# A change to a kernel

A Trainium2 kernel in Tile. Each change is traced through the code before it is run; then its result is given, and at the end why.

## The inputs

From the reference program:

~~~python
D_MODEL = 1024
BATCH = 1
SEQ = 256
DEPTH = 2
CTX_LEN = 256
GRID_W = 64
HEAD_DIM = D_MODEL // 16
N_FOURIER_GROUPS = 4
N_NA_HEADS = 4
N_GLA_HEADS = 4
N_GQA_HEADS = 4
N_GQA_KV_HEADS = 2
GQA_GROUP = N_GQA_HEADS // N_GQA_KV_HEADS
GLA_DK = HEAD_DIM // 2
GLA_DV = HEAD_DIM
GLA_GATE_RANK = 16
GLA_TAU = 16.0
GLA_CHUNK = 64
NA_ROWS = 8
NA_COLS = 16
Q_BLOCK = 128
D_FF = 256 * ((8 * D_MODEL // 3 + 255) // 256)
ROPE_THETA = 10000.0
EPS = 1e-6
N_MOD = 9
W_FOURIER = N_FOURIER_GROUPS * HEAD_DIM
W_NA = N_NA_HEADS * HEAD_DIM
W_GLA = N_GLA_HEADS * GLA_DV
W_GQA = N_GQA_HEADS * HEAD_DIM
D_MIX = W_FOURIER + W_NA + W_GLA + W_GQA
D_IN = sum(w for _, w in IN_LAYOUT)
MEM_LEN = 256
ROPE_THETA_2 = 500000.0
MLA_HEADS = 8
MLA_NOPE = 64
MLA_ROPE = 32
MLA_V = 64
MLA_Q_LORA = 384
MLA_KV_LORA = 256
DIFF_HEADS = 8
DIFF_D = 64
DIFF_ROT = DIFF_D // 4
MEM_HEADS = 4
MEM_HD = 128
N_BRANCH = 3
D_FF_2 = 4 * D_MODEL
DEEPNORM_ALPHA = (2 * DEPTH) ** 0.25
LN_EPS = 1e-5
def setup_inputs(seed=0):
    out = dict(first_inputs(seed))
    for name, value in second_inputs(seed + 1).items():
        if name != "x":
            out[name + "_2"] = value
    return out
def setup_inputs(seed=0):
    import zlib
    import numpy as np
    out = dict(_drawn_inputs(seed))
    spreads = {}
    factors = {'na_q_norm': 8.0,
     'na_k_norm': 8.0,
     'na_rpb': 8.0,
     'gla_w_gate_f': 3.041,
     'gla_b_gate_f': 8.0,
     'gla_w_gate_b': 3.152,
     'gla_b_gate_b': 8.0,
     'gla_norm': 3.786,
     'gqa_q_norm': 8.0,
     'gqa_k_norm': 8.0,
     'b_gate_2': 8.0,
     'mla_q_norm_2': 8.0,
     'mla_kv_norm_2': 8.0,
     'diff_subln_2': 8.0}
    for name, (base, spread) in spreads.items():
        noise = np.random.default_rng([zlib.crc32(name.encode()), seed]).standard_normal(out[name].shape)
        drawn = base * np.exp(spread * noise) if base else spread * noise
        out[name] = jnp.asarray(drawn.astype(out[name].dtype))
    for name, factor in factors.items():
        out[name] = (out[name] * factor).astype(out[name].dtype)
    return out
~~~

## The kernel

This version passes the check below. Parts that the changes do not touch are left out, as marked.

~~~python
import math
from contextlib import ExitStack
from itertools import islice
from types import SimpleNamespace
import numpy as np
import concourse.bacc as bacc
import concourse.bass as bass
import concourse.tile as tile
from concourse import mybir
from concourse.bass_utils import run_bass_kernel_spmd
F32 = mybir.dt.float32
F32R = mybir.dt.float32r
I32 = mybir.dt.int32
U8 = mybir.dt.uint8
AF = mybir.ActivationFunctionType
ALU = mybir.AluOpType
AX = mybir.AxisListType
PSUM = bass.MemoryType.PSUM
P = 128
D = 1024
KD = D // P
S = 256
DEPTH = 2
D_FF = 2816
NFF = D_FF // P
D_IN = 2336
N_IN = 7328
D_FF2 = 4096
NFF2 = D_FF2 // P
EPS = 1e-6
LN_EPS = 1e-5
ALPHA = (2 * DEPTH) ** 0.25
OFF = dict(fourier=0, na_q=256, na_k=512, na_v=768, gla_qk=1024, gla_v=1280, gla_r=1536,
           gates=1792, gqa_q=1824, gqa_kv=2080)
OFF2 = dict(c=0, dq=672, dk=1696, dv=2720, mq=3744, gates=4256)
LEVELS = [16, 8, 4, 2]
NMASK = len(LEVELS) + 1
ORDER = [('gla_in', 99), ('na_in', 99), ('na', 99), ('gla', 99), ('gqa_in', 99), ('gate', 99), ('gla_out', 99), ('gqa', 99), ('fourier', 99)]
MIX = (2, 3, 4, 5, 6, 7, 0, 1)
CST = {}
def _cst_layout():
    o = 0
    for name, w in (("ident", 128), ("oD", 128), ("eps", 2), ("hm", 4), ("inv", 4), ("b64", 128), ("one", 1)):
        CST[name] = (o, o + w)
        o += w
    return o
FILL = ((4, 1, ()), (4, 1, ()), (4, 1, ()), (4, 1, ()), (2, 2, ()), (1, 2, (0,)), (0, 1, (1,)), (1, 0, (2,)))
TAIL = 1
NCST = _cst_layout()
FST = {"bcs": (0, 256), "cl": (256, 768), "sl": (768, 1280)}
# ... lines 51 to 55 left out
def build(nc, tc, A, out, tap=None, upto=99):
    tap = tap or (lambda *a: None)
    with ExitStack() as ctx:
        _build(ctx, nc, tc, A, out, tap, upto)
def _build(ctx, nc, tc, A, out, tap, upto):
    act = nc.scalar.activation
    V = nc.vector
    newest = [None]
    def mm(*args, **kw):
        newest[0] = nc.tensor.matmul(*args, **kw)
        return newest[0]
    pool = lambda name, bufs=1, c=ctx, **k: c.enter_context(tc.tile_pool(name=name, bufs=bufs, **k))
    cp = pool("cp")
    wp = pool("wp", 1)
    pp = pool("pp", space=PSUM)
    BANKS = dict(mm=3, s=2, pt=1, po=1, pl=1)
    def PM(name, tag="mm"):
        return pp.tile([P, 512], F32, name=name, tag=tag, bufs=BANKS[tag])
    cst = cp.tile([P, NCST], F32, name="cst")
    first = CST["eps"][1]
    nc.sync.dma_start(out=cst[:, :first], in_=A["cst"][:, :first])
    C = {k: cst[:, a:b] for k, (a, b) in CST.items()}
    eps6, eps5 = C["eps"][:, 0:1], C["eps"][:, 1:2]
    vec2 = cp.tile([P, DEPTH, NV2], F32, name="vec2")
    fst = cp.tile([P, 1280], F32, name="fst")
    nlam = cp.tile([P, DEPTH], F32, name="nlam")
    x_all = cp.tile([P, KD, S], F32, name="x_all")
    xx = [x_all[:, d] for d in range(KD)]
    both = lambda t: t.unsqueeze(1).to_broadcast([P, 2, S])
    r2 = lambda t: t.rearrange("p (a b) -> p a b", b=256)
    r4 = lambda t: t.rearrange("p (a b) -> p a b", b=512)
    WB, HB = 4, 4
    loaded = []
    def raw_panel(srcs, n, new=lambda: wp.tile([P, 1024], F32, name="w", tag="w", bufs=WB)):
        out = []
        for src in srcs:
            kc = src.shape[0] // P
            k0, step = 0, kc
            while k0 < kc:
# ... lines 95 to 98 left out
                w = w[:, : (k1 - k0) * n].rearrange("p (k n) -> p k n", n=n)
                loaded.append(nc.sync.dma_start(out=w, in_=src[k0 * P:k1 * P].rearrange("(k p) n -> p k n", p=P)))
                out.append(w)
                k0 = k1
        return out
    def split(src, hi, lo):
        act(out=hi, in_=src, func=AF.Copy)
        V.tensor_tensor(out=lo, in0=src, in1=hi.bitcast(F32), op=ALU.subtract)
    def biased_split(src, b, hi, lo):
        act(out=hi, in_=src, func=AF.Identity, bias=b)
        V.scalar_tensor_tensor(out=lo, in0=src, scalar=b, in1=hi.bitcast(F32), op0=ALU.add, op1=ALU.subtract)
    WIDE, NARROW, MOVING = 8, 24, 36
    MOVING2 = (4, 12, 16, 20, 24, 28, 32, 40, 44, 48, 52, 56)
    LATE = 28
    def panel(*srcs, off=WIDE):
        n = srcs[0].shape[1]
        hs, ls = [], []
        for w in raw_panel(srcs, n):
            kc = w.shape[1]
            t = wp.tile([P, 2112], F32R, name="whl", tag="whl", bufs=HB)
            h, o = (t[:, a:a + kc * n].rearrange("p (k n) -> p k n", n=n) for a in (off, off + 1024))
            split(w, h, o)
            for k in range(kc):
                hs.append(h[:, k])
                ls.append(o[:, k])
        return hs, ls
    def panel_apart(tp, src):
        tags = iter(("P", "P", "PT", "PT", "P", "PT", "d2", "d2"))
        part = lambda name: tp.tile([P, 512], F32R, name=name, tag=(t := next(tags)), bufs=2 if t == "d2" else 3)
        hs, ls = [], []
        for w in raw_panel([src], 256):
            for i in (0, 2):
                h, o = r2(part("fh")), r2(part("fl"))
                split(w[:, i:i + 2], h, o)
                hs += [h[:, 0], h[:, 1]]
                ls += [o[:, 0], o[:, 1]]
        return hs, ls
    def mm3(ps, terms):
        n = len(terms)
        for i, (lh, ll, rh, rl) in enumerate(terms):
            mm(ps, lh, rh, start=i == 0, stop=False)
            mm(ps, lh, rl, start=False, stop=False)
            mm(ps, ll, rh, start=False, stop=i == n - 1)
    def lin_T(ps, pan, sel, H, c0, c1, step=512):
        ph, pl = pan
        for c in range(c0, c1, step):
            e = min(c1, c + step)
            mm3(ps[:, c - c0:e - c0], [(sel(ph[k]), sel(pl[k]), H[0][k][:, c:e], H[1][k][:, c:e])
                                       for k in range(len(H[0]))])
    def lin_tok(ps, pan, sel, H, t0):
        ph, pl = pan
        mm3(ps, [(H[0][k][:, t0:t0 + P], H[1][k][:, t0:t0 + P], sel(ph[k]), sel(pl[k]))
                 for k in range(len(H[0]))])
    def cols(a, b):
        return lambda x: x[:, a:b]
    order = mybir.DependencyInfo(mybir.DependencyClass.NoSync, mybir.DependencyReason.DATA)
    behind = lambda i, j: tc.add_manual_dep(i.ins, j.ins.name, order, reason="order")
    tables = {"others": [], "load": None}
    def other_table(ins):
        tables["others"].append(ins)
    def ln_exp_table():
        if tables["others"]:
            ld = nc.scalar.preload_act_table_set("natural_log_exp_and_others")
            for i in tables["others"][-4:]:
                tc.add_manual_dep(ld.ins, i.ins.name, order, reason="table set")
            tables["others"], tables["load"] = [], ld
    def ln(**kw):
        i = act(func=AF.Ln, **kw)
        if tables["load"] is not None:
            tc.add_manual_dep(i.ins, tables["load"].ins.name, order, reason="table set")
        return i
    def log_sigmoid(ps, n, m, tp, biases=(0.0,)):
        e = tp.tile([P, 512], F32, name="lse", tag="lse", bufs=2)[:, :n]
        w = n // len(biases)
        for i, b in enumerate(biases):
            o = slice(i * w, i * w + w)
            act(out=e[:, o], in_=ps[:, o], func=AF.Abs, bias=b)
            V.tensor_scalar(out=m[:, o], in0=ps[:, o], scalar1=b, scalar2=0.0, op0=ALU.add, op1=ALU.min)
        act(out=e, in_=e, func=AF.Exp, scale=-1.0)
        ln(out=e, in_=e, bias=1.0)
        V.tensor_tensor(out=m, in0=m, in1=e, op=ALU.subtract)
    def rs_tiles(tp):
        return [tp.tile([P, 512], F32, name=n, tag="rs", bufs=2) for n in ("rsy", "rst")]
    def rstd(p, tiles, eps=EPS):
        n = p.shape[-1]
        y, t = (i[:, :n] for i in tiles)
        ln(out=y, in_=p, bias=eps6 if eps == EPS else eps5)
        act(out=y, in_=y, func=AF.Exp, scale=-0.5)
        act(out=t, in_=y, func=AF.Square)
        V.scalar_tensor_tensor(out=t, in0=p, scalar=eps, in1=t, op0=ALU.add, op1=ALU.mult)
        V.scalar_tensor_tensor(out=t, in0=t, scalar=-3.0, in1=y, op0=ALU.add, op1=ALU.mult)
        return t
    flow = []
    def scores(parts, tp, bias=None, after=None):
# ... lines 193 to 205 left out
        nm = tp.tile([P, 2], F32, name="nm", tag="nm", bufs=6)[:, :m]
        sm = tp.tile([P, 2], F32, name="sm", tag="sm", bufs=6)[:, :m]
        V.tensor_reduce(out=nm, in_=s[:, :o].rearrange("p (m n) -> p m n", m=m), axis=AX.X, op=ALU.max, negate=True)
        p = tp.tile([P, 512], F32, name="p", tag="P", bufs=3)
# ... lines 210 to 212 left out
        V.reciprocal(out=sm, in_=sm)
        return p, sm, n
    def transposed(p, nb, tp, after=None):
        pt = PM("pt", "pt")
        for b in range(nb):
            newest[0] = nc.tensor.transpose(pt[:, b * P:(b + 1) * P], p[:, b * P:(b + 1) * P], C["ident"])
            if b == 0 and after:
                behind(newest[0], after)
        o = tp.tile([P, 512], F32, name="pts", tag="PT", bufs=3)
        act(out=o[:, : nb * P], in_=pt[:, : nb * P], func=AF.Copy)
        return o
    def weights(parts, tp, bias=None):
        p, r, n = scores(parts, tp, bias)
        for j in range(len(parts)):
            w = slice(j * n, j * n + n)
            V.tensor_scalar(out=p[:, w], in0=p[:, w], scalar1=r[:, j:j + 1], scalar2=None, op0=ALU.mult)
        return transposed(p, len(parts) * n // P, tp)
    def mem_keys(panels, M, t0, dst):
        for c, pn in enumerate(panels):
            ps = PM("pmk")
            for j in range(2):
                lin_T(ps[:, j * 256:j * 256 + 256], pn, cols(j * P, j * P + P), M, t0, t0 + 256)
            act(out=dst[:, c * 512:c * 512 + 512], in_=ps, func=AF.Copy)
    def mem_values(l, M, t0, dst):
        for c in range(2):
            pn = panel(A["mem_w_kv_2"][l][:, 512 + c * 256:768 + c * 256], off=MOVING2[2 * l + c])
            ps = PM("pmv")
            for tb in range(2):
                lin_tok(ps[:, tb * 256:tb * 256 + 256], pn, cols(0, 256), M, t0 + tb * P)
            act(out=r2(dst).rearrange("p (t c) n -> p t c n", c=2)[:, :, c], in_=r2(ps), func=AF.Copy)
    c1 = ExitStack()
    bp = c1.enter_context(tc.tile_pool(name="bp", bufs=1))
    z_all = cp.tile([P, KD, S], F32, name="z_all")
    zz = [z_all[:, d] for d in range(KD)]
    seqs = (x_all, z_all)
    axial = bp.tile([P, 512], F32, name="axial")
    vec1 = bp.tile([P, DEPTH, NV1], F32, name="vec1")
    nc.gpsimd.dma_start(out=vec1, in_=A["vec1"])
    bmod = bp.tile([P, DEPTH, 72], F32, name="bmod")
    nc.gpsimd.dma_start(out=bmod, in_=A["b_mod"])
    wg = bp.tile([P, DEPTH, 2, P], F32, name="wg")
    masks = bp.tile([P, NMASK, 32], U8, name="masks")
    cc = bp.tile([P, KD, 2], F32, name="cc")
# ... lines 256 to 259 left out
    mp = c1.enter_context(tc.tile_pool(name="mp", bufs=1))
    sc = mp.tile([P, 256], F32, name="sc", tag="SQ", bufs=1).rearrange("p (k n) -> p k n", n=32)
    V.memset(sc, 0.0)
    other_table(act(out=sc[:, :, 2:4], in_=cc, func=AF.Tanh, scale=0.5))
    V.scalar_tensor_tensor(out=cc, in0=sc[:, :, 2:4], scalar=1.0, in1=cc, op0=ALU.add, op1=ALU.mult)
    V.memset(sc[:, :, 2:4], 0.0)
    act(out=sc[:, :, 0:2], in_=cc, func=AF.Copy, scale=0.5)
    gv = bp.tile([P, DEPTH, NV1], F32, name="gv")
    V.tensor_scalar(out=gv, in0=vec1, scalar1=-0.5, scalar2=None, op0=ALU.mult)
    V.tensor_scalar(out=gv[:, :, 0:1], in0=gv[:, :, 0:1], scalar1=0.125, scalar2=None, op0=ALU.mult)
    V.tensor_scalar(out=gv[:, :, 2:3], in0=gv[:, :, 2:3], scalar1=0.125, scalar2=None, op0=ALU.mult)
    mods = [bp.tile([P, 72, 2], F32, name=f"mod{l}") for l in range(DEPTH)]
    def mod_panels(js, **kw):
        for j in js:
# ... lines 274 to 278 left out
            rows = mp.tile([P, 256], F32, name="mrow", tag="rpb", bufs=2)
# ... lines 280 to 282 left out
                nc.tensor.transpose(pt[:, b * P:(b + 1) * P], rows[:, b * P:(b + 1) * P], C["ident"])
# ... lines 284 to 291 left out
        V.tensor_tensor(out=m, in0=m, in1=bmod[:, l, a:b].unsqueeze(2).to_broadcast([P, b - a, 2]), op=ALU.add)
# ... lines 293 to 301 left out
    def mvec(l, i, d, s):
        return mods[l][:, 8 * i + d, s:s + 1]
    slab = lambda name, dt=F32: mp.tile([P, 512], dt, name=name, tag="slab", bufs=10)
    gslab = lambda name, dt=F32: mp.tile([P, 512], dt, name=name, tag="gslab", bufs=10)
    nslab = lambda name, dt=F32: mp.tile([P, 512], dt, name=name, tag="nslab", bufs=3)
    tmp = lambda name="t": mp.tile([P, 512], F32, name=name, tag="tmp", bufs=3)
    def mixing_constants(after):
        loads = []
        for t, n in ((cst[:, first:], A["cst"][:, first:]), (vec2, A["vec2"]), (wg, A["wg"]), (fst, A["fst"]),
                     (axial, A["axial"])):
            loads.append(nc.sync.dma_start(out=t, in_=n))
        mi = mp.tile([P, 512], I32, name="mi", tag="tmp", bufs=3)[:, : NMASK * 32].rearrange("p (m t) -> p m t", t=32)
        loads.append(nc.sync.dma_start(out=mi, in_=A["masks"]))
        V.tensor_copy(out=masks, in_=mi)
        for i in loads:
            behind(i, after)
    def gather(acc, sq, dp):
        if dp == 0:
            V.tensor_tensor(out=acc, in0=sq[:, :S], in1=sq[:, S:], op=ALU.add)
        elif dp < 3:
            for j in range(2):
                V.tensor_tensor(out=acc, in0=acc, in1=sq[:, j * S:j * S + S], op=ALU.add)
    def gathered(ps, acc, sq, dp):
        for i, src in enumerate([acc] if dp == 2 else [sq[:, :S], sq[:, S:]]):
            mm(ps[:, :S], C["oD"], src, start=dp == 2, stop=i == 1)
    class Norm:
        def __init__(self, l, ish, isc, ahead, late=False):
            self.args = l, ish, isc
            self.ahead, self.late = ahead, late
            self.ps, self.t, self.H, self.first = {}, None, ([], []), []
        def first_panel(self):
            self.first.append(panel_apart(mp, self.ahead[0]))
        def add(self, dp, *ss):
            for s in ss:
                if self.t is None:
                    self.t = rs_tiles(mp)
                sq = tmp("sq")
                acc = self.t[1][:, s * S:s * S + S]
                act(out=r2(sq), in_=seqs[s][:, 2 * dp:2 * dp + 2], func=AF.Square)
                gather(acc, sq, dp)
                if dp >= 2:
                    if dp == 2:
                        self.ps[s] = PM("pn", ("pl", "pt")[s])
                    gathered(self.ps[s], acc, sq, dp)
        def finish(self, s):
            if not self.first:
                self.first_panel()
            y = self.rstd(s)
            self.apply(s, y)
            if s == 0:
                self.first += [panel(w, off=WIDE if self.late else NARROW) for w in self.ahead[1:]]
        def rstd(self, s):
            if s == 0:
                ln_exp_table()
            return rstd(self.ps[s][:, :S], [i[:, s * S:s * S + S] for i in self.t])
        def place(self):
            if not self.H[0]:
                o = LATE if self.late else 0
                self.h, self.l = ([r4(mp.tile([P, 1088], F32R, name=n, tag=n, bufs=4)[:, o:o + 1024]) for _ in range(4)]
                                  for n in ("hh", "hl"))
                for i, ts in enumerate((self.h, self.l)):
                    self.H[i].extend(t[:, j] for t in ts for j in range(2))
# ... lines 364 to 381 left out
    def residual(l, i, d, ps, s):
        V.scalar_tensor_tensor(out=seqs[s][:, d], in0=ps, scalar=mvec(l, i, d, s), in1=seqs[s][:, d], op0=ALU.mult,
                               op1=ALU.add)
    def project(l, i, src, G, nseq, norm=None, side=None, order=None):
        held = []
# ... lines 387 to 421 left out
    def ffn(l, n, H, first, igate, nseq, norm, side=None, step=256):
        w1, w3, w2 = (A[f"ffn{n}_w{i}"][l] for i in (1, 3, 2))
        n = nseq * S
        G = ([], [])
        def hidden(c0, c1, step=512):
            for c in range(c0, c1, 2):
# ... lines 428 to 438 left out
                for j in range(2):
                    u = us[j]
                    th = tmp("th")
                    other_table(act(out=th[:, :n], in_=u[:, :n], func=AF.Tanh, scale=0.5))
                    V.scalar_tensor_tensor(out=th[:, :n], in0=th[:, :n], scalar=1.0, in1=u[:, :n], op0=ALU.add,
# ... lines 444 to 448 left out
                    gh, gl = (t[:, o:o + n] for t in (gslab("gh", F32R), slab("gl", F32R)))
                    split(th[:, :n], gh, gl)
                    G[0].append(gh)
                    G[1].append(gl)
# ... lines 453 to 458 left out
                    norm if g1 == NFF else None, side)
    def headnorm(raw, n, gain, dst, tiles=None, tag="po", apart=None):
        parts = [(slice(64 * j, 64 * j + 64), t) for j, t in enumerate(apart)] if apart else [(slice(0, P), dst)]
        if raw is not None:
            for r, d in parts:
                act(out=d[r], in_=raw[r], func=AF.Copy)
        sq, *tiles = tiles or [tmp("sqh"), *rs_tiles(mp)]
        sq = sq[:, :n]
        act(out=sq, in_=raw if apart else dst, func=AF.Square)
        def rest():
            pq = PM("phn", tag)
            after = newest[0]
            behind(mm(pq[:, :n], C["b64"], sq, start=True, stop=True), after)
            y = rstd(pq[:, :n], tiles)
            for r, d in parts:
                V.scalar_tensor_tensor(out=d[r], in0=d[r], scalar=gain[r], in1=y[r], op0=ALU.mult, op1=ALU.mult)
        return rest
    def heads_apart(*ts):
        for j, t in enumerate(ts):
            nc.gpsimd.memset(t[64 - 64 * j:128 - 64 * j], 0.0)
        return ts
    def mixing(l, H, first, last, side=None):
        W = A["w_in"][l]
        nT = 256 if last else 512
        zq = not last
        def wpan(name, n=256):
            if side:
                side()
            if name == "gla_qk":
                return first[0]
            wide = name in ("na_k", "gqa_kv") or not last
            return panel(W[:, OFF[name]:OFF[name] + n], off=MOVING if name in ("gla_v", "na_v") else WIDE if wide else NARROW)
        T = SimpleNamespace()
        MX = ([None] * KD, [None] * KD)
        def new_out(new, *ks):
            for k in ks:
                o = LATE if last else 0
                MX[0][k], MX[1][k] = (new(n, F32R)[:, o:o + nT] for n in ("mh", "ml"))
        def put(k, w, src):
            split(src, MX[0][k][:, w], MX[1][k][:, w])
        def gla_in():
            pan = wpan("gla_qk")
# ... lines 501 to 519 left out
            BC = []
# ... lines 521 to 528 left out
                        V.tensor_tensor_scan(out=a[:, o:o + 256], data0=C["one"].to_broadcast([P, 256]), data1=e[:, o:o + 256], initial=0.0,
                                             op0=ALU.mult, op1=ALU.add)
                    else:
                        V.tensor_tensor_scan(out=a[:, o:o + 256][:, ::-1], data0=C["one"].to_broadcast([P, 256]), data1=e[:, o:o + 256][:, ::-1],
                                             initial=0.0, op0=ALU.mult, op1=ALU.add)
# ... lines 534 to 546 left out
        def gla():
            gq, gk, bb, cc_ = T.gla
            gla_v = T.gla_v
            TAU = 1.0 / 16.0
            kz = mp.tile([P, 2, 256], F32, name="kz", tag="d2", bufs=2)
# ... lines 552 to 558 left out
                    nc.tensor.transpose(pt[:, (2 * dr + b) * P:(2 * dr + b + 1) * P], kz[:, dr, b * P:(b + 1) * P], C["ident"])
# ... lines 560 to 577 left out
            for s in range(nT // 256):
                o = 256 * s
                bs, cs, qs, ks = (t[:, o:o + 256] for t in (bb, cc_, gq, gk))
                qh = mp.tile([P, 4, 256], F32, name="qh", tag="qh", bufs=1)
                for h in range(4):
                    if h % 2 == 0:
                        V.tensor_scalar(out=qh[:, h], in0=qs, scalar1=C["hm"][:, h:h + 1], scalar2=None, op0=ALU.mult)
                    else:
                        act(out=qh[:, h], in_=qs, func=AF.Copy, scale=C["hm"][:, h:h + 1])
                def level(B):
                    hf = B // 2
                    nb = 256 // B
                    d = mp.tile([P, 2, 256], F32, name="dl", tag="d2", bufs=2)
# ... lines 591 to 601 left out
                    qm = mp.tile([P, 4, 256], F32, name="qm", tag="qm", bufs=1)
                    V.tensor_tensor(out=qm, in0=qh, in1=d[:, 0:1].to_broadcast([P, 4, 256]), op=ALU.mult)
                    return qm, d[:, 1]
                def products(qm, ke, n, other):
                    ps = PM("pl", "pl")
                    for kb in range(2):
                        for c in range(0, P, n):
                            o = c ^ n if other else c
                            mm(ps[c:c + n, 4 * n * kb:4 * n * kb + 4 * n].rearrange("p (h t) -> p h t", h=4), ke[:, kb * P + c:kb * P + c + n],
                               qm[:, :, kb * P + o:kb * P + o + n], start=True, stop=True)
                    return ps[:, : 8 * n].rearrange("p (b h t) -> p b h t", b=2, h=4)
                qm, ke = level(256)
                ST = []
# ... lines 615 to 622 left out
                SD = mp.tile([P, 2, 4, P], F32, name="SD", tag="SD", bufs=1)
# ... lines 624 to 628 left out
                SQ = mp.tile([P, 256], F32, name="SQ", tag="SQ", bufs=1)
                SQ = SQ.rearrange("p (b h t) -> p b h t", b=2, h=4)
                act(out=SQ, in_=products(*level(32), 32, False), func=AF.Copy)
                yield
                def put_masked(i, ps):
                    m = masks[:, i:i + 1, :].unsqueeze(1).to_broadcast([P, 2, 4, 32])
                    V.copy_predicated(out=SQ, mask=m, data=ps)
                for i, B in enumerate(LEVELS):
                    put_masked(i, products(*level(B), 32, False))
                    yield
                k2 = mp.tile([P, 2, 256], F32, name="k2", tag="d2", bufs=2)[:, 0]
                V.tensor_scalar(out=k2, in0=ks, scalar1=2.0, scalar2=None, op0=ALU.mult)
                put_masked(NMASK - 1, products(qh, k2, 32, False))
                for c in range(0, P, 32):
                    act(out=SD[c:c + 32, :, :, c:c + 32], in_=SQ[c:c + 32], func=AF.Copy)
                for j in range(2):
                    po = PM("pgo", "pl")
                    for qb in range(2):
                        dst = po[:, qb * P:(qb + 1) * P]
                        if s == 0:
                            for dr in range(2):
                                mm(dst, st[:, dr * 256 + j * P:dr * 256 + j * P + P],
                                   qx[:, dr * 256 + qb * P:dr * 256 + (qb + 1) * P], start=dr == 0, stop=False)
                        for kb in range(2):
                            for e in range(2):
                                h = 2 * j + e
                                mm(dst[64 * e:64 * e + 64], gla_v(2 * s + kb, 64 * h, 64 * h + 64),
                                   SD[:, kb, h, :] if kb == qb else ST[kb][:, h, :], start=s == 1 and kb == 0, stop=kb == 1)
                    if s == 0:
                        go.append(mp.tile([P, 512], F32, name="go", tag="go", bufs=2))
                    act(out=go[j][:, o:o + 256], in_=po[:, :256], func=AF.Copy)
                yield
            for j in range(2):
                tiles = [mp.tile([P, n], F32, name="gn", tag=t, bufs=b) for t, n, b in (("qm", 1024, 1), ("d2", 512, 2), ("d2", 512, 2))]
                headnorm(None, nT, gv[:, l, 4:5], go[j][:, :nT], tiles, "pl")()
            yield
        rests = []
        def later(f=None):
            for g in rests:
                g()
            rests[:] = [f] if f else []
# ... lines 670 to 697 left out
        def na():
            nq, nk, na_v = T.nq, T.nk, T.na_v
            new_out(slab, 2, 3)
            for hp in range(2):
                bts = []
                for j in range(2):
                    bt = mp.tile([P, 512], F32, name="rpb", tag="rpb", bufs=2)
# ... lines 705 to 735 left out
        def gqa_in():
            gqt = mp.tile([P, 3, 512], F32, name="gqt", tag="gqt", bufs=1)
# ... lines 738 to 758 left out
                nc.tensor.transpose(pt[:, b * P:(b + 1) * P], vt[:, b * P:(b + 1) * P], C["ident"])
# ... lines 760 to 798 left out
        def gate():
            pan = wpan("gla_r")
            T.sr = []
            for j in range(2):
                ps = PM("pgr")
                lin_T(ps[:, :nT], pan, cols(j * P, j * P + P), H, 0, nT)
                o = slab("sr")[:, :nT]
                log_sigmoid(ps[:, :nT], nT, o, mp)
                act(out=o, in_=o, func=AF.Exp)
                V.tensor_tensor(out=o, in0=o, in1=ps[:, :nT], op=ALU.mult)
                T.sr.append(o)
            yield
        def fourier():
            fb, fc, fs = fst[:, :256], fst[:, 256:768], fst[:, 768:]
            pan = wpan("fourier")
            U = []
# ... lines 815 to 820 left out
            FQ = []
# ... lines 822 to 838 left out
        def gla_out():
            new_out(gslab, 4, 5)
            for j in range(2):
                go = T.go[j][:, :nT]
                V.tensor_tensor(out=go, in0=go, in1=T.sr[j], op=ALU.mult)
                put(4 + j, slice(0, nT), go)
            yield
# ... lines 846 to 854 left out
    def tables2():
        tile = lambda dt, tag: mp.tile([P, 512], dt, name="tab", tag=tag, bufs=2)
        lt = r2(tile(F32, "rpb"))
        for l in range(DEPTH):
# ... lines 859 to 862 left out
            ls = cp.tile([P, 2], F32, name="ls", tag="ls", bufs=2)
# ... lines 864 to 867 left out
        posi = tile(I32, "rpb")
        nc.gpsimd.dma_start(out=posi[:, :256], in_=A["positions_2"].to_broadcast([P, 256]))
        posf, k = posi[:, 256:].bitcast(F32), posi[:, :256].bitcast(F32)
        V.tensor_copy(out=posf, in_=posi[:, :256])
        MAGIC = 12582912.0
        C1 = 6.28125
        C2 = float(np.float32(round((2 * math.pi - C1) * 2 ** 19) / 2 ** 19))
        C3 = float(np.float32(2 * math.pi - C1 - C2))
        PI = 3.1415925
        angles = []
        for t in range(2):
            both_ = r2(tile(F32, "lse"))
            for cs in range(2):
                a = both_[:, cs]
                V.tensor_scalar(out=a, in0=posf, scalar1=C["inv"][:, 2 * t + cs:2 * t + cs + 1], scalar2=None, op0=ALU.mult)
                V.tensor_scalar(out=k, in0=a, scalar1=1.0 / (2 * math.pi), scalar2=MAGIC, op0=ALU.mult, op1=ALU.add)
                V.tensor_scalar(out=k, in0=k, scalar1=MAGIC, scalar2=None, op0=ALU.subtract)
# ... lines 885 to 895 left out
    def _block2(c2):
        xp = c2.enter_context(tc.tile_pool(name="x2", bufs=1))
        xp.tile([P, 8], F32, name="pad")
        parts = xp.tile([P, 16 * S + 64], F32R, name="xhl")[:, LATE:LATE + 16 * S].rearrange("p (i d n) -> p i d n", i=2, n=S)
        mp = c2.enter_context(tc.tile_pool(name="b2", bufs=1))
        big = lambda name, dt=F32: r2(mp.tile([P, 2112], dt, name=name, tag="big", bufs=7)[:, LATE:LATE + 2048])
        med = lambda name, dt=F32: mp.tile([P, 1088], dt, name=name, tag="med", bufs=8)[:, LATE:LATE + 1024]
        tmp = lambda name="t": mp.tile([P, 512], F32, name=name, tag="tmp", bufs=5)
        x2 = lambda dp: x_all[:, 2 * dp:2 * dp + 2]
        mean = {n: mp.tile([P, P], F32, name=f"mean{n}") for n in (384, 256)}
        mean[128] = C["b64"]
        lks = [mp.tile([P, 2, 2, 256], F32R, name=f"lk{i}") for i in range(2)]
        for t in lks:
            for c in range(2):
                nc.gpsimd.memset(t[64 - 64 * c:128 - 64 * c, c].bitcast(F32), 0.0)
        for n, t in mean.items():
            V.memset(t, 1.0 / n)
        class Parts:
            def __init__(self):
                self.h, self.l = [], []
            def add(self, d, b=None):
                h, o = parts[:, 0, d], parts[:, 1, d]
                if b is None:
                    split(xx[d], h, o)
                else:
                    biased_split(xx[d], b, h, o)
                self.h.append(h)
                self.l.append(o)
            def __getitem__(self, i):
                return (self.h, self.l)[i]
        X = Parts()
# ... lines 927 to 930 left out
        def vec(l, name, k):
            a = VEC2[name][0] + k
            return vec2[:, l, a:a + 1]
# ... lines 934 to 937 left out
        def memory():
            mh, ml = big("memh", F32R), big("meml", F32R)
            for i, r in enumerate(raw_panel([A["memT"]], 256)):
                split(r, mh[:, 4 * i:4 * i + 4], ml[:, 4 * i:4 * i + 4])
            return [mh[:, k] for k in range(KD)], [ml[:, k] for k in range(KD)]
        def rope(q, rot, ct, st_, rows, nh):
            b = lambda t: t[rows].unsqueeze(1).to_broadcast([rows.stop - rows.start, nh, 256])
            V.tensor_tensor(out=rot, in0=rot, in1=b(st_), op=ALU.mult)
            V.tensor_tensor(out=q, in0=q, in1=b(ct), op=ALU.mult)
            V.tensor_tensor(out=q, in0=q, in1=rot, op=ALU.add)
        def rms2(raws, mat, l, name, hi, lo):
            n = len(raws)
            pq = PM("prm", "pl")
            for k, r in enumerate(raws):
                sq = tmp("sq2")[:, :256]
                act(out=sq, in_=r, func=AF.Square)
                mm(pq[:, :256], mean[mat], sq, start=k == 0, stop=k == n - 1)
            y = rstd(pq[:, :256], rs_tiles(mp))
            for k, r in enumerate(raws):
                t = tmp("rm2")[:, :256]
                V.scalar_tensor_tensor(out=t, in0=r, scalar=vec(l, name, k), in1=y, op0=ALU.mult, op1=ALU.mult)
                split(t, hi[:, k], lo[:, k])
        class LayerNorm:
            def __init__(self, factor):
                self.d, self.v, self.factor = PM("pld", "pl"), PM("plv", "po"), factor
                self.t = rs_tiles(mp)
# ... lines 964 to 981 left out
            def finish(self, l, g, b, final):
# ... lines 983 to 987 left out
                X = None if final else Parts()
# ... lines 989 to 1006 left out
        for l in range(DEPTH):
            W = A["w_in_2"][l]
            pan = lambda o, n=256: panel(W[:, o:o + n])
            def lin2(pn, name, tag="mm"):
                ps = PM(name, tag)
                for j in range(2):
                    lin_T(ps[:, j * 256:j * 256 + 256], pn, cols(j * P, j * P + P), X, 0, 256)
                return ps
# ... lines 1015 to 1026 left out
            CQ = ([cqh[:, k] for k in range(3)], [cql[:, k] for k in range(3)])
            CK = ([ckh[:, k] for k in range(2)], [ckl[:, k] for k in range(2)])
# ... lines 1029 to 1042 left out
            R = slice(64, 96)
# ... lines 1044 to 1107 left out
            def prepare(hp):
# ... lines 1109 to 1111 left out
                lq = r2(mp.tile([P, 512], F32R, name="lq", tag="tmp", bufs=5))
# ... lines 1113 to 1123 left out
            G = [None] * 3
            def gate(br, c):
                if c == 0:
                    G[br] = big("gate")
                pn, ps = pan(OFF2["gates"] + 1024 * br + 256 * c), PM("pga")
                for j in range(2):
                    lin_T(ps[:, 256 * j:256 * j + 256], pn, cols(j * P, j * P + P), X, 0, 256)
                    yield
                for j in range(2):
                    other_table(act(out=G[br][:, 2 * c + j], in_=ps[:, 256 * j:256 * j + 256], func=AF.Tanh, scale=-0.5,
                                    bias=vec(l, "bg", 8 * br + 2 * c + j)))
            wb = A["w_branch_2"][l]
            OM = ([moh[:, k] for k in range(4)], [mol[:, k] for k in range(4)])
            OE = ([eh[:, k] for k in range(4)], [el[:, k] for k in range(4)])
# ... lines 1138 to 1150 left out
            D = []
            def subln(hp):
                if not D:
                    ln_exp_table()
                    D.extend((big("dh", F32R), big("dl", F32R)))
                w = slice(2 * hp, 2 * hp + 2)
                y = rstd(dk[:, w].rearrange("p a b -> p (a b)"), rs_tiles(mp), eps=LN_EPS)
                t = tmp("dn")
                V.scalar_tensor_tensor(out=r2(t), in0=dq[:, w], scalar=vec(l, "sub", 0), in1=r2(y), op0=ALU.mult, op1=ALU.mult)
                split(r2(t), D[0][:, w], D[1][:, w])
            def others():
                for br in (0, 2, 1):
                    for c in range(4):
                        yield from gate(br, c)
                for dp in range(4):
                    yield from merge(dp)
            todo = others()
            ready = {0: prepare(0)}
            def attend(u, after=None):
                hp, qb = divmod(u, 2)
                if qb == 0 and hp < 3:
                    ready[hp + 1] = prepare(hp + 1)
                a, b_, lk = ready[hp]
                w = slice(qb * P, qb * P + P)
                (p0, r0, _), (p1, r1, _) = (
                    scores([((a[:, c, j, w], b_[:, c, j]), (a[:, c, j, w], lk[:, c, j]))
                            for j in range(2)], mp, after=after) for c in range(2))
                for j in range(2):
                    u, v_ = p0[:, 256 * j:256 * j + 256], p1[:, 256 * j:256 * j + 256]
                    V.tensor_scalar(out=v_, in0=v_, scalar1=r1[:, j:j + 1], scalar2=nlam[:, l:l + 1], op0=ALU.mult,
                                    op1=ALU.mult)
                    V.scalar_tensor_tensor(out=u, in0=u, scalar=r0[:, j:j + 1], in1=v_, op0=ALU.mult, op1=ALU.add)
                return p0
            squares = []
            def mean_square(hp, after):
                pq = PM("pds", "pl")
                behind(mm(pq, mean[128], squares.pop(), start=True, stop=True), after)
                act(out=dk[:, 2 * hp:2 * hp + 2], in_=r2(pq), func=AF.Copy)
            p = attend(0)
            for u, (n0, n1, sub) in enumerate(FILL):
                hp, qb = divmod(u, 2)
                for _ in islice(todo, n0):
                    pass
# ... lines 1194 to 1198 left out
                for _ in islice(todo, n1):
                    pass
                after = newest[0]
                w = slice(qb * P, qb * P + P)
                po = PM("pdo", "po")[:, :256]
                for j in range(2):
                    h = 2 * hp + j
                    for b in range(2):
                        ins = mm(po[:, j * P:j * P + P], dv[:, b, P * h:P * h + P], pt[:, (2 * j + b) * P:(2 * j + b + 1) * P],
                                 start=b == 0, stop=b == 1)
                        if j == b == 0:
                            behind(ins, after)
                act(out=dq[:, 2 * hp:2 * hp + 2, w], in_=po.rearrange("p (j q) -> p j q", j=2), func=AF.Copy)
                if qb:
                    squares.append(tmp("sqd"))
                    act(out=r2(squares[0]), in_=dq[:, 2 * hp:2 * hp + 2], func=AF.Square)
                if u == 7:
                    for _ in islice(todo, TAIL):
                        pass
                    mean_square(3, newest[0])
                for i in sub:
                    subln(i)
# ... lines 1221 to 1224 left out
            OD = ([D[0][:, k] for k in range(8)], [D[1][:, k] for k in range(8)])
            gmh, gml = big("mgh", F32R), big("mgl", F32R)
            for dp in range(4):
# ... lines 1228 to 1232 left out
                w = slice(2 * dp, 2 * dp + 2)
                m = r2(tmp("m"))
                V.scalar_tensor_tensor(out=m, in0=G[1][:, w], scalar=1.0, in1=r2(ps), op0=ALU.subtract, op1=ALU.mult)
                V.tensor_tensor(out=m, in0=m, in1=G[0][:, w], op=ALU.add)
                act(out=gmh[:, w], in_=m, func=AF.Copy, scale=-0.5)
                V.scalar_tensor_tensor(out=gml[:, w], in0=m, scalar=-0.5, in1=gmh[:, w].bitcast(F32), op0=ALU.mult, op1=ALU.subtract)
            norm = LayerNorm(ALPHA)
            MG = ([gmh[:, k] for k in range(8)], [gml[:, k] for k in range(8)])
            for dp in range(4):
                if l == 0 and dp == 3:
                    M = memory()
# ... lines 1244 to 1252 left out
            X = norm.finish(l, "g1", "b1", False)
# ... lines 1254 to 1256 left out
            def hidden(g, c0, c1):
                if g not in hid:
                    hid[g] = (big("gh2", F32R), big("gl2", F32R))
                gh, gl = hid[g]
                for c in range(c0, c1):
                    o = g * 1024 + c * 256
                    ps = lin2(panel(A["mlp_w1_2"][l][:, o:o + 256]), "pm1")
                    t = tmp("rl")
                    act(out=t, in_=ps, func=AF.Relu)
                    V.tensor_tensor(out=t, in0=t, in1=ps, op=ALU.mult)
                    split(r2(t), gh[:, 2 * c:2 * c + 2], gl[:, 2 * c:2 * c + 2])
# ... lines 1268 to 1272 left out
            for g in range(4):
# ... lines 1274 to 1277 left out
                GG = ([gh[:, k] for k in range(8)], [gl[:, k] for k in range(8)])
# ... lines 1279 to 1288 left out
            X = norm.finish(l, "g2", "b2", l == DEPTH - 1)
# ... lines 1290 to 1297 left out
    crow = dram.tile([2, D], F32, name="crow")
    def dots(first=False):
        tile = lambda tag, w=1024: mp.tile([P, w], F32, name="dot", tag=tag, bufs=1)[:, :1024]
        c2, count = [], []
        def step(l, f):
# ... lines 1303 to 1312 left out
            w = tile("gqt", 1536) if len(count) % 3 == 0 else wp.tile([P, 1024], F32, name="w", tag="w", bufs=WB)
# ... lines 1314 to 1320 left out
    def stepper(todo, each, skip):
        calls = []
        def side(n=1):
            calls.append(None)
            for _ in range(each if len(calls) > skip else 0):
                if todo:
                    todo.pop(0)()
        return side
    def ffn_ahead(l, n):
        return [A[f"ffn{n}_w{i}"][l][:, :2 * P] for i in (1, 3)]
# ... lines 1331 to 1341 left out
    for l in range(DEPTH):
# ... lines 1343 to 1360 left out
        MX = mixing(l, norm.H, norm.first, last)
# ... lines 1362 to 1367 left out
        def side2():
            if todo and todo.pop(0):
                for i, r in enumerate(raw_panel([A["memT"]], 256)):
                    for j in range(2):
                        split(r[:, 2 * j:2 * j + 2], norm.h[2 * i + j][:, :, S:], norm.l[2 * i + j][:, :, S:])
# ... lines 1373 to 1378 left out
        if last:
            mem_keys(now.first, now.H, S, mk[0])
            now.first = [panel(w) for w in ffn_ahead(l, 2)]
            later = [lambda: None, lambda: None, tables2]
            side = lambda n=1: later and later.pop(0)()
        else:
            step = dots()
# ... lines 1386 to 1400 left out
    for d in range(0, KD, 2):
        nc.sync.dma_start(out=out[d * P:(d + 2) * P].rearrange("(k p) n -> p k n", p=P), in_=x_all[:, d:d + 2])
def _consts():
    c = np.zeros((P, NCST), np.float32)
    def put(name, v):
        a, b = CST[name]
        c[:, a:b] = v
    p = np.arange(P)
    put("ident", np.eye(P))
    put("oD", 1.0 / D)
    put("b64", (p[:, None] // 64 == p[None] // 64) / 64.0)
    put("hm", (p[:, None] // 32 == np.arange(4)[None]).astype(np.float32))
    put("one", 1.0)
    put("eps", np.array([EPS, LN_EPS], np.float32))
    inv = np.zeros((P, 4), np.float32)
    im = np.float32(500000.0) ** (-np.arange(0, 32, 2, dtype=np.float32) / np.float32(32))
    idf = np.float32(500000.0) ** (-np.arange(0, 16, 2, dtype=np.float32) / np.float32(16))
    for r in range(32):
        inv[64 + r, 0] = im[r % 16]
        inv[64 + r, 1] = im[r % 16] * (-1 if r < 16 else 1)
    for h in (0, 64):
        for r in range(16):
            inv[h + r, 2] = idf[r % 8]
            inv[h + r, 3] = idf[r % 8] * (-1 if r < 8 else 1)
    put("inv", inv)
    k = np.arange(64)
    a64 = 2 * np.pi * np.outer(k, k) / 64
    b64 = (p[:, None] // 64 == p[None] // 64)
    f = np.zeros((P, 1280))
    f[:, 0:128] = np.tile(np.cos(a64), (2, 2)) * b64
    f[:, 128:256] = np.tile(np.sin(a64), (2, 2)) * b64
    t = np.arange(256)
    aL = 2 * np.pi * (np.outer(t, t) % 256) / 256
    f[:, 256:768] = (np.cos(aL) / 128).reshape(2, P, 256).transpose(1, 0, 2).reshape(P, 512)
    f[:, 768:1280] = (-np.sin(aL) / 128).reshape(2, P, 256).transpose(1, 0, 2).reshape(P, 512)
    row, col = (t // 64).astype(np.float32), (t % 64).astype(np.float32)
    fr = np.float32(10000.0) ** (-np.arange(16, dtype=np.float32) / np.float32(16))
    ang = np.concatenate([row[:, None] * fr, col[:, None] * fr], -1).astype(np.float32).T.astype(np.float64)
    ax = np.zeros((P, 512))
    for h in range(2):
        ax[64 * h:64 * h + 32, :256] = np.cos(ang)
        ax[64 * h + 32:64 * h + 64, :256] = np.cos(ang)
        ax[64 * h:64 * h + 32, 256:] = -np.sin(ang)
        ax[64 * h + 32:64 * h + 64, 256:] = np.sin(ang)
    m = np.zeros((P, NMASK, 32), np.int32)
    p, q = p[:, None] % 32, np.arange(32)[None]
    for i, B in enumerate(LEVELS):
        m[:, i] = p // B == q // B
    m[:, NMASK - 1] = p == q
    return c, f.astype(np.float32), ax.astype(np.float32), m
def _rpb_layout(rpb):
    r, c = np.arange(256) // 64, np.arange(256) % 64
    cs = np.clip(c - 8, 0, 48)
    inside = (c[None] >= cs[:, None]) & (c[None] < cs[:, None] + 16)
    ri = r[None] - r[:, None] + 7
    ci = np.clip(c[None] - c[:, None] + 15, 0, 30)
    b = np.where(inside, rpb[:, :, ri, ci], np.float32(-1e30))
    return np.ascontiguousarray(b.reshape(DEPTH, 4, 2, P, 256).transpose(0, 1, 3, 2, 4))
def arrays(i):
# ... lines 1460 to 1473 left out
    two = lambda n: np.tile(f(n), (1, 2))
# ... lines 1475 to 1477 left out
    a["vec2"] = np.concatenate([ch(n) for n in ("mla_q_norm_2", "mla_kv_norm_2", "diff_subln_2", "b_gate_2", "ln1_g_2",
                                                "ln1_b_2", "ln2_g_2", "ln2_b_2")], -1)
    z = np.zeros((DEPTH, 16, P), np.float32)
    a["wg"] = np.stack([np.concatenate([f("gla_w_gate_f"), z], 1), np.concatenate([z, f("gla_w_gate_b")], 1)],
                       1).transpose(2, 0, 1, 3)
    a["wg"] = np.concatenate([a["wg"]] * 4, 0)
    g = OFF["gqa_q"]
    a["w_gq"] = f("w_in")[:, :, g:g + 256].reshape(DEPTH, D, 2, 2, 64).swapaxes(2, 3).reshape(DEPTH, D, 256)
    a["rpb"] = _rpb_layout(f("na_rpb"))
    a["cst"], a["fst"], a["axial"], a["masks"] = _consts()
    return {k: np.ascontiguousarray(v) for k, v in a.items()}
def kernel(**inputs):
    nc = bacc.Bacc("TRN2", target_bir_lowering=False, num_devices=1, dynamic_dma_scratch_size=8192)
    a = arrays(inputs)
    A = {k: nc.dram_tensor("in_" + k, v.shape, mybir.dt.from_np(v.dtype), kind="ExternalInput").ap() for k, v in a.items()}
    out = nc.dram_tensor("out_xT", (D, S), F32, kind="ExternalOutput").ap()
    with tile.TileContext(nc) as tc:
        build(nc, tc, A, out)
    r = run_bass_kernel_spmd(nc, [{"in_" + k: v for k, v in a.items()}], core_ids=[0])
    return np.ascontiguousarray(r.results[0]["out_xT"].T)[None]
~~~

## The check

Each version is built for the chip and then run in the instruction-level simulator with its race detector on. The run must end, and the outputs must be finite and agree with the reference within bounds. A version can fail by a data race, a semaphore race, a deadlock, NaN or inf, wrong values, a read of memory that it has not written, or a refusal by the build. The simulator fills memory that was never written with NaN and refuses most reads of bytes that still belong to an earlier tile. Tile gives a tile its slot at its first write; tiles of one tag take their slots in the order in which the code first writes them, while other ready work may be reordered; a deadlock over slots is found when the kernel is built.

## Change 1, to the kernel above

~~~diff
--- before.py
+++ after.py
@@ -40,7 +40,7 @@
 CST = {}
 def _cst_layout():
     o = 0
-    for name, w in (("ident", 128), ("oD", 128), ("eps", 2), ("hm", 4), ("inv", 4), ("b64", 128), ("one", 1)):
+    for name, w in (("ident", 128), ("oD", 128), ("eps", 2), ("hm", 4), ("inv", 4), ("one", 1)):
         CST[name] = (o, o + w)
         o += w
     return o
@@ -76,6 +76,7 @@
     nc.sync.dma_start(out=cst[:, :first], in_=A["cst"][:, :first])
     C = {k: cst[:, a:b] for k, (a, b) in CST.items()}
     eps6, eps5 = C["eps"][:, 0:1], C["eps"][:, 1:2]
+    ones = cp.tile([P, P], F32R, name="ones")
     vec2 = cp.tile([P, DEPTH, NV2], F32, name="vec2")
     fst = cp.tile([P, 1280], F32, name="fst")
     nlam = cp.tile([P, DEPTH], F32, name="nlam")
@@ -313,6 +314,9 @@
         mi = mp.tile([P, 512], I32, name="mi", tag="tmp", bufs=3)[:, : NMASK * 32].rearrange("p (m t) -> p m t", t=32)
         loads.append(nc.sync.dma_start(out=mi, in_=A["masks"]))
         V.tensor_copy(out=masks, in_=mi)
+        mo = tmp("mo")[:, :P]
+        loads.append(nc.sync.dma_start(out=mo, in_=A["b64"]))
+        act(out=ones, in_=mo, func=AF.Copy)
         for i in loads:
             behind(i, after)
     def gather(acc, sq, dp):
@@ -468,7 +472,10 @@
         def rest():
             pq = PM("phn", tag)
             after = newest[0]
-            behind(mm(pq[:, :n], C["b64"], sq, start=True, stop=True), after)
+            hi, lo = (mp.tile([P, 512], F32R, name=m, tag=t, bufs=b)[:, :n] for m, t, b in (("sqa", "tmp", 3), ("sqb", "lse", 2)))
+            split(sq, hi, lo)
+            behind(mm(pq[:, :n], ones, hi, start=True, stop=False), after)
+            mm(pq[:, :n], ones, lo, start=False, stop=True)
             y = rstd(pq[:, :n], tiles)
             for r, d in parts:
                 V.scalar_tensor_tensor(out=d[r], in0=d[r], scalar=gain[r], in1=y[r], op0=ALU.mult, op1=ALU.mult)
@@ -903,13 +910,15 @@
         tmp = lambda name="t": mp.tile([P, 512], F32, name=name, tag="tmp", bufs=5)
         x2 = lambda dp: x_all[:, 2 * dp:2 * dp + 2]
         mean = {n: mp.tile([P, P], F32, name=f"mean{n}") for n in (384, 256)}
-        mean[128] = C["b64"]
         lks = [mp.tile([P, 2, 2, 256], F32R, name=f"lk{i}") for i in range(2)]
         for t in lks:
             for c in range(2):
                 nc.gpsimd.memset(t[64 - 64 * c:128 - 64 * c, c].bitcast(F32), 0.0)
         for n, t in mean.items():
             V.memset(t, 1.0 / n)
+        m128 = tmp("m128")[:, :P]
+        V.memset(m128, 1.0 / P)
+        act(out=ones, in_=m128, func=AF.Copy)
         class Parts:
             def __init__(self):
                 self.h, self.l = [], []
@@ -1184,7 +1193,10 @@
             squares = []
             def mean_square(hp, after):
                 pq = PM("pds", "pl")
-                behind(mm(pq, mean[128], squares.pop(), start=True, stop=True), after)
+                hi, lo = (mp.tile([P, 512], F32R, name=n, tag="tmp", bufs=5) for n in ("sqe", "sqf"))
+                split(squares.pop(), hi, lo)
+                behind(mm(pq, ones, hi, start=True, stop=False), after)
+                mm(pq, ones, lo, start=False, stop=True)
                 act(out=dk[:, 2 * hp:2 * hp + 2], in_=r2(pq), func=AF.Copy)
             p = attend(0)
             for u, (n0, n1, sub) in enumerate(FILL):
@@ -1408,7 +1420,6 @@
     p = np.arange(P)
     put("ident", np.eye(P))
     put("oD", 1.0 / D)
-    put("b64", (p[:, None] // 64 == p[None] // 64) / 64.0)
     put("hm", (p[:, None] // 32 == np.arange(4)[None]).astype(np.float32))
     put("one", 1.0)
     put("eps", np.array([EPS, LN_EPS], np.float32))
@@ -1485,6 +1496,8 @@
     a["w_gq"] = f("w_in")[:, :, g:g + 256].reshape(DEPTH, D, 2, 2, 64).swapaxes(2, 3).reshape(DEPTH, D, 256)
     a["rpb"] = _rpb_layout(f("na_rpb"))
     a["cst"], a["fst"], a["axial"], a["masks"] = _consts()
+    p = np.arange(P)
+    a["b64"] = ((p[:, None] // 64 == p[None] // 64) / 64.0).astype(np.float32)
     return {k: np.ascontiguousarray(v) for k, v in a.items()}
 def kernel(**inputs):
     nc = bacc.Bacc("TRN2", target_bir_lowering=False, num_devices=1, dynamic_dma_scratch_size=8192)
~~~

### Trace

1. The diff, hunk by hunk.
- `_cst_layout`: drops `b64`; `cst` loses 128 columns and `one` moves.
- New tile `ones`, [128,128] F32R, in pool `cp`.
- `mixing_constants`: new `tmp` tile `mo`, a sync DMA from `A["b64"]`, a ScalarE copy into `ones`.
- `headnorm.rest`: new F32R tiles `sqa` (tag `tmp`, 3 slots) and `sqb` (tag `lse`, 2 slots), a `split`, two matmuls into `pq` in place of one.
- `_block2`: `mean[128] = C["b64"]` removed; new `m128` (block-2 `tmp`, 5 slots) set to 1/128 and copied into `ones`.
- `mean_square`: `sqe`, `sqf` in tag `tmp`, a `split`, two matmuls into `pds` (tag `pl`).
- `_consts` drops `put("b64")`; `arrays` adds `a["b64"]`.

2. Constant layout. Before: ident 0:128, oD 128:256, eps 256:258, hm 258:262, inv 262:266, b64 266:394, one 394:395. After: one 266:267, NCST 267. `first` stays 258. `C` and `put` both index through `CST`, so host and device move together. The printed uses of `C["b64"]` are the two that the diff removes. Uses in gla_in, na_in, gqa_in or merge are left out and are not judged.

3. Values. Old block 1: `C["b64"]` is block-diagonal 1/64; `a["b64"]` is the same expression, and 1/64 is a power of two. Old block 2: the loop `V.memset(t, 1.0 / n)` ran over `mean` including key 128, so it overwrote `C["b64"]` with 1/128. The new `m128` gives the same 1/128 everywhere. `hi + lo` rebuilds `sq`, so `ones.T @ hi + ones.T @ lo` is the old mean. `rms2` uses `mean[mat]` for the latents of width 384 and 256, keys that remain.

4. Who writes `ones` first? `act(out=ones, in_=mo, ...)` in `mixing_constants`, which also loaded the old `b64` through `cst[:, first:]`. Every `headnorm` had to be traced after that load, so it is traced after the new write. The block-2 overwrite is a write after reads on one tile and Tile orders it after the last `headnorm` matmul. `m128` is written by the memset before its one read.

5. Operand legality. `mo` is F32 and its source is F32, so the sync DMA does not cast. The Trainium skill, page "DMA: Bandwidth & Descriptors", states that an F32R destination always casts and needs GpSimd; staging through `mo` avoids that. `ones`, `hi` and `lo` are all F32R in SBUF, produced by ScalarE or VectorE. Each matmul has K=128, M=128, n of 256 or 512, within one bank. The group is start=True over `pq[:, :n]`, then start=False over the same columns. The Trainium skill, page "PSUM — Partial Sum Buffer", states that the first matmul clears and sets the bits and the second then accumulates. `pq` is its own tile with its own bank, so no other group's start clears it between the two.

6. Space. `cp` gains 512 B per partition for `ones` and `cst` loses 512 B. The new tiles are [128,512] at 4 bytes, 2 KiB, equal to the slots of `tmp` and `lse`; both tags exist in `mp` already with the same `bufs` (`log_sigmoid(..., mp)` uses `lse`, 2). There is no growth.

7. `mo` in `mixing_constants`. `mi` and `mo` take two of three `tmp` slots, each waiting behind `after`. Their readers, `tensor_copy` and the `act` copy, depend only on their own DMA, so each slot is released without needing another `tmp` tile. The new ScalarE copy sits after the DMA it waits on. The call site is left out.

8. Can `sqa` starve in tag `tmp` (3 slots)? The deferred pattern is `later(f)`: it runs the older `rest`, then stores the new one. The argument `headnorm(...)` is evaluated before `later` runs. Trip k: `headnorm` k writes `sqh_k`; `later` then runs `rest` k-1, which writes `sqa_{k-1}`. Live at that point: `sqh_{k-1}` (read by `split`), `sqh_k`, `sqa_{k-1}`: three of three. `sqh_{k-1}` is released after the VectorE subtract, `sqa_{k-1}` after its matmul. This fits exactly, provided no further `tmp` tile is live.

9. Is that pattern what default tiles allow? With default tiles each `headnorm` takes two `rs` tiles of a 2-slot tag, first written inside `rest`, so two pending head norms are possible: the `rs` tiles of k are written only after those of k-1 are released. The count of three in step 8 therefore stands as the printed worst case. A fourth `tmp` tile, written before the `rest` and read after it by work that itself depends on the `rest`, would close a cycle. The callers na_in and gqa_in are left out, so that is not decided here.

10. Release of `sqa` needs the matmul, which needs `lo` only for the second matmul and `pq` in tag `po` (1 bank). In the old code `sqh` was also held until `pq` got its bank, so the bank wait is not new. `sqb` needs one `lse` slot. In `log_sigmoid` the tile `e` is written and last read inside the call, so it is not held across a `rest`. `tables2` holds two `lse` tiles at once (`both_`, appended to `angles`). It is placed in `side` under `if last:` after `mixing`, so it is traced after the last `headnorm`; the `sqb` writes come first in tag order and release before `both_` is written. The tile `e` in gla_in may be an `lse` tile held over the scans; those lines are left out.

11. `gla` end: `headnorm(None, nT, ..., tiles, "pl")()` keeps `sq` in tag `qm` and runs `rest` at once, j=0 then j=1. It needs one `tmp`, one `lse` and `pl`. `ORDER` runs na_in and na before gla with count 99, so little is interleaved; at most a pending `sqh` shares `tmp`: two of three.

12. `mean_square` in block 2, `tmp` 5 slots. Live at the call for hp in the loop: `sqd` 1, `sqe`, `sqf` 2, plus `lq` tiles from `prepare`. At u=0 `lq` for hp 0 and 1 exist. `sqd` for hp 0 is written at u=1. By the printed `p = attend(0)` ahead of the loop, attend runs one step ahead: attend(2) prepares hp 2 near u=1, when `lq0` has its last reader attend(1) traced. So `lq1`, `lq2`, `sqd`, `sqe`, `sqf` make five of five for hp 0; hp 1 gives `lq2`, `lq3` and the same five; hp 3 at u=7 has three. `dn` and merge temporaries are written and consumed within their call. Whether `lq` is returned by `prepare`, and whether merge holds a `tmp` over a `yield`, is left out. Merge starts after 24 gate yields; FILL sums reach 5,10,15,20,24 at u=4, by which time fewer `lq` tiles remain.

13. Neighbours. The new `split` copies use `AF.Copy`; the Trainium skill, page "ScalarE: Activation LUTs", states copy is in every table set, so no table order changes. `behind(..., after)` points to an earlier matmul, giving no cycle.

14. Weighing. Values, layout, first writes and the PSUM groups close. The riskiest new access is the write of `sqa` in the 3-slot `tmp` tag, closed on printed lines by `later` keeping a single pending rest (`rests[:] = [f] if f else []`); block 2 fits five of five. Both margins are zero, so a slot deadlock from unseen holders is possible but not shown. The forecast is a pass, with deadlock next.

Verdict before the run: it passes the check (chance of passing: 57 in 100).

### Result

The version passed the check. It also gave the right result on a Trainium2 chip.

## Why change 1 passed

A near version deadlocked:

~~~text
DeadlockException: Deadlock detected!
Tile gkz_4357 (needed by I-4359, InstMemset from kernel.py::484) is waiting for a slot of tag 'nslab' of pool 'mp' (bufs=3); all of that tag's slots are held by gkz_4356, nk_3421, nk_3468.
Tile rpb_3710 (needed by I-3711, InstDMACopy from kernel.py::712) is waiting for a slot of tag 'rpb' (without tag= or offset=, a tile's tag is its name) of pool 'mp' (bufs=2); all of that tag's slots are held by rpb_3616, rpb_3618.
Tile rsy_3337 (needed by I-3379, InstActivation from kernel.py::167) is waiting for a slot of tag 'rs' of pool 'mp' (bufs=2); all of that tag's slots are held by rst_3338, rst_3372.
[cut]
~~~

From that version to this one (the hunks that bear on the fault; 3 others are left out):

~~~diff
--- before.py
+++ after.py
@@ -467,11 +467,12 @@
             for r, d in parts:
                 act(out=d[r], in_=raw[r], func=AF.Copy)
-        hi, lo, *tiles = tiles or [mp.tile([P, 512], F32R, name=m, tag="tmp", bufs=3) for m in ("sqh", "sql")] + rs_tiles(mp)
-        sq, hi, lo = tiles[1][:, :n], hi[:, :n], lo[:, :n]
+        sq, *tiles = tiles or [tmp("sqh"), *rs_tiles(mp)]
+        sq = sq[:, :n]
         act(out=sq, in_=raw if apart else dst, func=AF.Square)
-        split(sq, hi, lo)
         def rest():
             pq = PM("phn", tag)
             after = newest[0]
+            hi, lo = (mp.tile([P, 512], F32R, name=m, tag=t, bufs=b)[:, :n] for m, t, b in (("sqa", "tmp", 3), ("sqb", "lse", 2)))
+            split(sq, hi, lo)
             behind(mm(pq[:, :n], ones, hi, start=True, stop=False), after)
             mm(pq[:, :n], ones, lo, start=False, stop=True)
~~~

The tightest place is the slot count of the deferred `headnorm`. `later` keeps one pending `rest`, and with a call of the form `later(headnorm(...))`, whose lines are left out, the next `headnorm` body is traced before that `rest` runs. The line `sq, *tiles = tiles or [tmp("sqh"), *rs_tiles(mp)]` makes the body write one `tmp` tile and no `rs` tile; `sqa`, `sqb` and both `rs` tiles are first written inside `rest`. Peak under that call form, counting `headnorm`'s own tiles only: two `sqh` and one `sqa`, three of three.

The near version set `sq` to `tiles[1]`, the `rst` tile, and wrote it in the body. That tile is also `t` in `rstd`, so it is held until its `rest` ends. Two head norms then hold both `rs` slots (`bufs=2`), and the first `rest` needs a third for `rsy` in `ln(out=y, in_=p, ...)`. The message shows this: `rsy_3337` waits on `rst_3338` and `rst_3372`, the latter likely the next head norm's. The `nslab` and `rpb` waits likely queue behind it. It also wrote `sqh` and `sql` early: four `tmp` tiles for three slots, but the fourth can wait for the matmuls of the first `rest`, which needs no further `tmp` tile, so that count alone closes no cycle.

The rule comes from the code and the message: a tile takes its slot at first write and keeps it through its last reader. The build found the cycle, so that version reached no chip.

The trace in hindsight. Steps 8 and 9 decided it: `rs` tiles are first written inside `rest`, and `tmp` holds two `sqh` plus `sqa`, three of three. Steps 8 and 10 are wrong on one point: `sqa` is also read by the VectorE subtract in `split`, which writes `lo`, so its release needs the `lse` slot of `sqb` as well as the first matmul. Steps 9 and 14 call the count of three printed, but it rests on the left-out callers of `later`. Step 12 rested on left-out lines: "five of five" assumes `prepare` returns `lq` and that attend runs one step ahead. The printed indexing `a[:, c, j, w]`, `b_[:, c, j]` and `lk[:, c, j]` does not fit the [128, 2, 256] view `lq`, so that count and the zero margin of step 14 for block 2 are not shown. Step 3 assumed `rms2` is called with keys 384 and 256; steps 4 and 7 rested on the unseen call site of `mixing_constants`; step 10 on the unseen `angles` lines. The pass settles the doubts on a fourth live `tmp` tile in na_in or gqa_in, on `lse` in gla_in, on `tmp` held in merge, and on unseen uses of `C["b64"]`.

To carry over. When a change adds or moves tiles in a function whose second half is deferred, count per tag the tiles first written before the deferred half runs, including those of the next call, plus those the deferred half itself needs, against `bufs`. Check in particular whether a scratch tile written early is one the deferred half still holds.
